# A change to a kernel

A Trainium2 kernel in raw Bass. Each change is traced through the code before it is run; then its result is given, and at the end why.

## The inputs

From the reference program:

~~~python
D_MODEL = 1024
BATCH = 1
SEQ = 256
DEPTH = 2
GLA_HEADS = 4
GLA_DK = 64
GLA_DV = 128
GLA_KEY = GLA_HEADS * GLA_DK
GLA_VAL = GLA_HEADS * GLA_DV
GATE_RANK = 16
GATE_NORMALIZER = 16.0
CHUNK = 64
CONV_CH = 512
CONV_WIDTH = 31
MIX_WIDTH = GLA_VAL + CONV_CH
IN_COLS = 2 * GLA_KEY + 2 * GLA_VAL + GATE_RANK + 2 * CONV_CH
D_FF = 2816
N_EXPERTS = 8
TOP_K = 2
N_DENSE = (DEPTH + 1) // 2
N_MOE = DEPTH // 2
EPS = 1e-6
kernel_name = "hybrid_gla_conformer_moe_trunk"
_drawn_inputs = setup_inputs
def setup_inputs(seed: int = 0) -> dict:
    key = jax.random.key(seed)
    ks = jax.random.split(key, 24)
    f32 = jnp.float32
    nrm = lambda k, s, sc: jax.random.normal(k, s, f32) * sc
    D = D_MODEL
    return {
        "x": jax.random.normal(ks[0], (BATCH, SEQ, D), f32),
        "ln1_w": 1.0 + nrm(ks[1], (DEPTH, D), 0.02),
        "w_in": nrm(ks[2], (DEPTH, D, IN_COLS), D ** -0.5),
        "w_gate_up": nrm(ks[3], (DEPTH, GATE_RANK, GLA_KEY), GATE_RANK ** -0.5),
        "b_gate": nrm(ks[4], (DEPTH, GLA_KEY), 0.1),
        "gla_norm_w": 1.0 + nrm(ks[5], (DEPTH, GLA_DV), 0.02),
        "conv_w": nrm(ks[6], (DEPTH, CONV_WIDTH, CONV_CH), CONV_WIDTH ** -0.5),
        "conv_b": nrm(ks[7], (DEPTH, CONV_CH), 0.02),
        "cn_w": 1.0 + nrm(ks[8], (DEPTH, CONV_CH), 0.02),
        "cn_b": nrm(ks[9], (DEPTH, CONV_CH), 0.02),
        "w_out": nrm(ks[10], (DEPTH, MIX_WIDTH, D), MIX_WIDTH ** -0.5),
        "ln2_w": 1.0 + nrm(ks[11], (DEPTH, D), 0.02),
        "wd_gate": nrm(ks[12], (N_DENSE, D, D_FF), D ** -0.5),
        "wd_up": nrm(ks[13], (N_DENSE, D, D_FF), D ** -0.5),
        "wd_down": nrm(ks[14], (N_DENSE, D_FF, D), D_FF ** -0.5),
        "w_router": nrm(ks[15], (N_MOE, D, N_EXPERTS), D ** -0.5),
        "we_gate": nrm(ks[16], (N_MOE, N_EXPERTS, D, D_FF), D ** -0.5),
        "we_up": nrm(ks[17], (N_MOE, N_EXPERTS, D, D_FF), D ** -0.5),
        "we_down": nrm(ks[18], (N_MOE, N_EXPERTS, D_FF, D), D_FF ** -0.5),
        "final_norm_w": 1.0 + nrm(ks[19], (D,), 0.02),
    }
def setup_inputs(seed=0):
    import zlib
    import numpy as np
    out = dict(_drawn_inputs(seed))
    spreads = {}
    factors = {}
    for name, (base, spread) in spreads.items():
        noise = np.random.default_rng([zlib.crc32(name.encode()), seed]).standard_normal(out[name].shape)
        drawn = base * np.exp(spread * noise) if base else spread * noise
        out[name] = __import__('jax').numpy.asarray(drawn.astype(out[name].dtype))
    for name, factor in factors.items():
        out[name] = (out[name] * factor).astype(out[name].dtype)
    return out
~~~

## The kernel

This version passes the check below. Parts that the changes do not touch are left out, as marked.

~~~python
from contextlib import ExitStack
import concourse.bass as bass
from concourse import mybir
F32 = mybir.dt.float32
F32R = mybir.dt.float32r
I32 = mybir.dt.int32
U8 = mybir.dt.uint8
ALU = mybir.AluOpType
ACT = mybir.ActivationFunctionType
AX = mybir.AxisListType.X
P = 128
UNIT = 2048
RAW = 11
RING = 6
# ... lines 15 to 17 left out
def trunk(nc, x, ln1_w, w_in, w_gate_up, b_gate, gla_norm_w, conv_w, conv_b, cn_w, cn_b, w_out,
          ln2_w, wd_gate, wd_up, wd_down, w_router, we_gate, we_up, we_down, final_norm_w, out):
    _, T, D = x.shape
    L, _, IN_COLS = w_in.shape
    RANK, KEY = w_gate_up.shape[1:]
    DV = gla_norm_w.shape[1]
    TAPS, CH = conv_w.shape[1:]
    VAL = w_out.shape[1] - CH
    HEADS = VAL // DV
    DK = KEY // HEADS
    FF = wd_gate.shape[2]
    NE = w_router.shape[2]
    TT, KD, CT, KT = T // P, D // P, CH // P, KEY // P
    HALF = D // 2
    assert (T, D, DK, DV, KEY, L) == (256, 1024, 64, P, 256, 2) and FF % 512 == 256 and NE == 8
    OFF_V, OFF_G = 2 * KEY, 2 * KEY + VAL
    OFF_R = OFF_G + VAL
# ... lines 35 to 75 left out
    with ctx:
        def sem(name):
            return ctx.enter_context(nc.semaphore(name))
        def on(stack):
            return lambda name, shape, dt=F32: stack.enter_context(nc.sbuf_tensor(name, shape, dt))
        sb = on(ctx)
        s_raw = ExitStack()
        raw = [on(s_raw)(f"raw{i}", [P, UNIT]) for i in range(RAW)]
        s_raw.close()
        w_lo = [sb(f"w_lo{i}", [P, UNIT], F32R) for i in range(RAW)]
        w_hi = sb("w_hi", [P, RING, UNIT], F32R)
        X = sb("X", [P, TT, D])
# ... lines 88 to 90 left out
        ident = sb("ident", [P, P])
        ones = sb("ones", [P, P])
        masks = sb("masks", [P, 8, P], U8)
        taps = sb("taps", [P, L, TAPS, CT])
        NPV = KT + 3 * CT + 1
# ... lines 96 to 98 left out
        wgu = sb("wgu", [RANK, L, KEY])
# ... lines 100 to 113 left out
        tap_rows = sc("tap_rows", [P, L, P])
        pv_rows = sc("pv_rows", [P, P])
        gr_raw = sc("gr_raw", [P, L, KD, RANK])
        rt_raw = sc("rt_raw", [P, KD, NE])
# ... lines 118 to 173 left out
        before = se("before", [P, P])
        slot_no = se("slot_no", [P, P])
        s4.close()
        YB = ctx.enter_context(nc.psum_tensor("YB", [P, 4, 512], F32))
        WBS = ctx.enter_context(nc.psum_tensor("WBS", [P, 4, 512], F32))
        WB = [WBS[:, i, :] for i in range(4)]
        raw_ready = [sem(f"raw_ready{i}") for i in range(RAW)]
        x_ready = [sem(f"x_ready{t}") for t in range(TT)]
        first_lnw_ready = sem("first_lnw_ready")
# ... lines 183 to 188 stand in the diff
        h_turned, t_hi_ready, t_lo_ready = sem("h_turned"), sem("t_hi_ready"), sem("t_lo_ready")
        tile_done = sem("tile_done")
        added = sem("added")
        half_done, half_added, x_turned, xT_ready = sem("half_done"), sem("half_added"), sem("x_turned"), sem("xT_ready")
        gr_done, gr_copied, logit_done = (sem(s) for s in ("gr_done", "gr_copied", "logit_done"))
        cgate_ready, cu_ready, pads_ready = (sem(s) for s in ("cgate_ready", "cu_ready", "pads_ready"))
        diag_ready, diag_used = sem("diag_ready"), sem("diag_used")
        conv_step = [sem(f"conv_step{c}") for c in range(CT)]
        gate_abs, gate_exp, gate_ln, gate_min, gate_sub, cum_ready = (sem(s) for s in ("gate_abs", "gate_exp", "gate_ln", "gate_min", "gate_sub", "cum_ready"))
        qk_ready, v_ready = sem("qk_ready"), sem("v_ready")
        dif_ready, decay_ready, qkE_ready, level_done, level_read = (sem(s) for s in (
            "dif_ready", "decay_ready", "qkE_ready", "level_done", "level_read"))
        coarse_read = sem("coarse_read")
        o_done, o_squared, o_summed, o_rooted, o_inverted, og_ready, o_gated, o_turned, mix_hi, mix_lo = (sem(s) for s in (
            "o_done", "o_squared", "o_summed", "o_rooted", "o_inverted", "og_ready", "o_gated", "o_turned", "mix_hi", "mix_lo"))
        c_summed, c_centred, c_squared, c_varied, c_rooted, c_inverted, c_scaled, c_silu, c_hi, c_lo = (sem(s) for s in (
            "c_summed", "c_centred", "c_squared", "c_varied", "c_rooted", "c_inverted", "c_scaled", "c_silu", "c_hi", "c_lo"))
        dgate_ready, dact_ready, dT_hi_ready, dT_lo_ready = (sem(s) for s in ("dgate_ready", "dact_ready", "dT_hi_ready", "dT_lo_ready"))
        counts_done, xs_half_ready, xs_lo_half_ready = sem("counts_done"), sem("xs_half_ready"), sem("xs_lo_half_ready")
        y_half_done, end_hi, end_lo, end_scaled, end_root = (sem(s) for s in ("y_half_done", "end_hi", "end_lo", "end_scaled", "end_root"))
        d_turned = sem("d_turned")
        logits_done, route_step, lead_exp, choice_ready, places_done, meta_ready, lead_ready = (sem(s) for s in (
            "logits_done", "route_step", "lead_exp", "choice_ready", "places_done", "meta_ready", "lead_ready"))
        cur_ready, sel_ready, gathered, xs_hi_ready, xs_lo_ready = (sem(s) for s in (
            "cur_ready", "sel_ready", "gathered", "xs_hi_ready", "xs_lo_ready"))
        picked_ready = sem("picked_ready")
        egate_ready, eact_ready, eT_done, eT_hi_ready, eT_lo_ready = (sem(s) for s in (
            "egate_ready", "eact_ready", "eT_done", "eT_hi_ready", "eT_lo_ready"))
        y_hi_ready, y_lo_ready, scattered, quad_added, selT_done, selT_ready = (sem(s) for s in (
            "y_hi_ready", "y_lo_ready", "scattered", "quad_added", "selT_done", "selT_ready"))
        out_stored = sem("out_stored")
        h_stored, rows_ready_at, xg_ready, xg_turned = sem("h_stored"), sem("rows_ready_at"), sem("xg_ready"), sem("xg_turned")
        rows_taken = sem("rows_taken")
# ... lines 222 to 224 left out
        SUM_AT = [16, 30]
        zeros_stored, y_stored, y_loaded, y_summed, dest_ready = (sem(s) for s in (
            "zeros_stored", "y_stored", "y_loaded", "y_summed", "dest_ready"))
        block = ctx.enter_context(nc.Block())
        LEVELS = [P, 64, 32, 16, 8, 4, 2, 1, 0]
# ... lines 230 to 244 stand in the diff
            return WB[TURN_BANKS[j][q]]
        def o_banks(k):
            return WBS[:, k:k + 2, :].rearrange("p a c -> p (a c)")
        def slot_use(n):
            return n % RAW, n // RAW + 1
        def hi_slot(n):
            return (n - MOE0) % (RING if n < MOE0 else MOE_RING)
        def hi_before(n):
            return n - (RING if n < MOE0 + MOE_RING else MOE_RING)
        wg_v = we_gate[0].rearrange("e (k p) f -> e p k f", p=P)
        wu_v = we_up[0].rearrange("e (k p) f -> e p k f", p=P)
# ... lines 256 to 267 stand in the diff
                    sp.dma_start(lnw[:], ln1_w[0].partition_broadcast(P)).then_inc(first_lnw_ready, 16)
            def load(n, src, k):
                slot, _ = slot_use(n)
                if n >= RAW:
                    sp.wait_ge(unit_used, used(n - RAW))
                sp.dma_start(raw[slot][:].rearrange("p (k c) -> p k c", k=k), src).then_inc(raw_ready[slot], 16)
            def load_mixer(l):
# ... lines 275 to 286 stand in the diff
            n = DENSE0
            for c in range(CHUNKS + 1):
                if c < CHUNKS:
                    load(n, wd_gate[0, :, 256 * c:256 * (c + 1)].rearrange("(k p) f -> p k f", p=P), 8)
# ... lines 291 to 296 left out
            def load_expert(e, item):
                for u, (what, c, part) in enumerate(plan):
                    slot, _ = slot_use(MOE0 + u)
                    sp.wait_ge(unit_used, item * N_FF + (MOE0 + u - RAW + 1))
                    if what == "down":
                        k0 = 4 * c + 2 * part
                        src, k = wd_v[e, :, k0:k0 + 2, :], 2
                    else:
                        w = wg_v if what == "gate" else wu_v
                        if c < EC - 1:
                            src, k = w[e, :, 4 * part:4 * part + 4, 512 * c:512 * (c + 1)], 4
                        else:
                            src, k = w[e, :, :, 512 * c:FF], 8
                    sp.dma_start(raw[slot][:].rearrange("p (k c) -> p k c", k=k), src).then_inc(raw_ready[slot], 16)
            sp.wait_ge(unit_used, used(MOE0 - RAW))
            for e in range(NE):
                load_expert(e, e)
            sp.wait_ge(meta_ready, 1)
# ... lines 315 to 319 left out
            for t in range(TT):
                sp.wait_ge(normed, 4 * TT + [1, 3][t])
                sp.dma_start(out[0, P * t:P * (t + 1), :], h[:, t, :]).then_inc(out_stored, 16)
            sp.wait_ge(out_stored, 16 * TT)
        norm_weights = [ln1_w[0], ln2_w[0], ln1_w[1], ln2_w[1], final_norm_w]
        @block.gpsimd
        def _(pool):
            steps = [0]
            def step(ins):
                steps[0] += 1
                ins.then_inc(pool_step, 1)
                pool.wait_ge(pool_step, steps[0])
# ... lines 332 to 409 left out
        def _(act):
            def hi(n, item=None):
                slot, use = slot_use(n)
                if item is None:
                    act.wait_ge(raw_ready[slot], 16 * use)
                    if hi_before(n) >= 0:
                        act.wait_ge(unit_used, used(hi_before(n)))
                else:
                    act.wait_ge(raw_ready[slot], item * (16 * N_FF // RAW) + 16 * use)
                    act.wait_ge(unit_used, item * N_FF + (n - MOE_RING + 1))
                act.activation(w_hi[:, hi_slot(n), :], raw[slot][:], ACT.Copy).then_inc(hi_ready, 1)
# ... lines 421 to 428 left out
            def turned(j, t):
                for g in range(2):
                    q = 2 * t + g
                    act.wait_ge(h_turned, 4 * j + q + 1)
                    act.activation(t_hi[:, 4 * g:4 * g + 4, P * t:P * (t + 1)], turn_bank(j, q).rearrange("p (k t) -> p k t", k=4),
                                   ACT.Copy).then_inc(t_hi_ready, 1)
# ... lines 435 to 442 left out
            def mixer(l):
                b = BASE[l]
                def decays(n):
                    Dif = Difs[:, n % 2]
                    act.wait_ge(dif_ready, 8 * l + n + 1)
                    if n == 0:
                        act.activation(Dif[:, :, 0:P], Dif[:, :, 0:P], ACT.Exp, scale=1.0 / 16.0)
                        act.activation(Dif[:, :, P:T], cum[:, :, P:T], ACT.Exp, scale=1.0 / 16.0).then_inc(decay_ready, 1)
                    else:
                        act.activation(Dif, Dif, ACT.Exp, scale=1.0 / 16.0).then_inc(decay_ready, 1)
                def v_half(g):
                    after_unit(number_of(l, f"V{g}"))
                    act.activation(v[:, :, 256 * g:256 * (g + 1)], in_bank(f"V{g}").rearrange("p (t c) -> p t c", t=TT),
                                   ACT.Copy).then_inc(v_ready, 1)
                def coarse(n):
# ... lines 458 to 461 left out
                    for r in range(2):
                        bank = YB[:, 2 * (n % 2) + r, :]
                        if n == 0:
                            act.activation(attx[:, r].rearrange("p a i -> p (a i)"), bank[:, 0:2 * P], ACT.Copy).then_inc(coarse_read, 1)
                            continue
                        for p0 in range(0, P, 2 * s):
                            act.activation(att[p0:p0 + s, r, :, p0 + s:p0 + 2 * s],
                                           bank.rearrange("p (a i) -> p a i", i=P)[p0:p0 + s, :, p0 + s:p0 + 2 * s],
                                           ACT.Copy).then_inc(coarse_read, 1)
                def conv_gate(g):
# ... lines 472 to 474 left out
                    if g == 0 and l:
                        act.wait_ge(c_silu, CT * l)
                    act.activation(cgate, in_bank(f"CB{g}").rearrange("p (c t) -> p c t", c=2),
                                   ACT.Sigmoid).then_inc(cgate_ready, 1)
                made = [0]
                def diagonals(count):
                    for c, w in PE_CONV[made[0]:made[0] + count]:
# ... lines 482 to 484 left out
                        act.activation(diag[:, made[0] % DIAGS, :], ident[:], ACT.Copy, scale=taps[:, l, w, c:c + 1]).then_inc(diag_ready, 1)
# ... lines 486 to 492 left out
                for k in range(KT):
                    act.activation(Difs[:, 0, k, :], YB[:, 1, T * k:T * (k + 1)], ACT.Abs,
                                   bias=pv[:, l, PV_BG + k:PV_BG + k + 1]).then_inc(gate_abs, 1)
                act.wait_ge(gate_abs, KT * (l + 1))
# ... lines 497 to 503 left out
                decays(0)
                decays(1)
                hi(b + 7)
                diagonals(DIAGS)
                after_unit(number_of(l, "Q"))
                act.activation(qk[:, 1].rearrange("p k t -> p (k t)"), in_bank("Q"), ACT.Copy, scale=DK ** -0.5).then_inc(qk_ready, 1)
                after_unit(number_of(l, "K"))
# ... lines 511 to 530 stand in the diff
                hi(b + 13)
                diagonals(3)
                decays(7)
                diagonals(6)
                preload(ACT.Silu)
# ... lines 536 to 548 left out
                act.activation(t_hi[:, 0:HEADS, :].rearrange("p h t -> p (h t)"), o_banks(0), ACT.Copy,
                               scale=pv[:, l, PV_GN:PV_GN + 1]).then_inc(mix_hi, 1)
                act.wait_ge(diag_used, len(PE_CONV) * (l + 1))
                act.activation(acc[:, 3, :], WB[3][:, 0:T], ACT.Identity, bias=pv[:, l, PV_CB + 3:PV_CB + 4]).then_inc(conv_step[3], 1)
# ... lines 553 to 558 left out
                for j in range(2):
                    act.wait_ge(c_scaled, 2 * l + j + 1)
                    for c in (2 * j, 2 * j + 1):
                        act.activation(c_sq.rearrange("p (c t) -> p c t", c=CT)[:, c, :], acc[:, c, :], ACT.Silu,
                                       scale=pv[:, l, PV_CW + c:PV_CW + c + 1], bias=pv[:, l, PV_CBB + c:PV_CBB + c + 1]).then_inc(c_silu, 1)
                    act.wait_ge(c_silu, CT * l + 2 * (j + 1))
# ... lines 565 to 578 stand in the diff
                act.activation(gr_hi[:, l], gr_raw[:, l], ACT.Copy).then_inc(small_hi, 1)
            hi(1)
            hi(2)
            hi(3)
            mixer(0)
# ... lines 584 to 591 left out
            def dense_turn(c, n_free):
# ... lines 593 to 598 left out
                act.activation(dT_hi[:, c % 2].rearrange("p f t -> p (f t)"), YB[:, 0, :] if c == 0 else dact[:], ACT.Copy).then_inc(dT_hi_ready, 1)
# ... lines 600 to 623 left out
            for g in range(2):
                act.wait_ge(gathered, g + 1)
                act.activation(xs_hi[:, 4 * g:4 * g + 4, :], YB[:, 2 + g, :].rearrange("p (k j) -> p k j", k=4), ACT.Copy).then_inc(
                    [xs_half_ready, xs_hi_ready][g], 1)
            def xs_half(g, count):
                act.wait_ge(xg_turned, count)
                act.activation(xs_hi[:, 4 * g:4 * g + 4, :], WB[2 * g].rearrange("p (k j) -> p k j", k=4), ACT.Copy).then_inc(
                    [xs_half_ready, xs_hi_ready][g], 1)
            def y_part():
                act.activation(y_hi, YB[:, 0:2, :].rearrange("p a c -> p (a c)"), ACT.Copy, scale=slot_gate[:]).then_inc(y_hi_ready, 1)
            def expert(i, prev, stored=True):
                preload(ACT.Silu)
                for u in range(N_FF):
# ... lines 637 to 647 left out
                    for c in range(EC):
                        if TURN[c] + 2 == u:
                            act.wait_ge(eT_done, i * EC + (c + 1))
                            w = 4 if c < EC - 1 else 2
                            act.activation(eT_hi[:, 0:w, :], YB[:, 3, 0:P * w].rearrange("p (f t) -> p f t", f=w), ACT.Copy).then_inc(eT_hi_ready, 1)
# ... lines 653 to 689 left out
        def _(dve):
            def lo(n, item=None):
                slot, _ = slot_use(n)
                if item is None:
                    dve.wait_ge(hi_ready, n + 1)
                else:
                    dve.wait_ge(hi_ready, item * N_FF + (n + 1))
                dve.tensor_tensor(w_lo[slot][:], raw[slot][:], w_hi[:, hi_slot(n), :].bitcast(F32), ALU.subtract).then_inc(lo_ready, 1)
            def normalize(j, t):
                m = TT * j + t + 1
                dve.wait_ge(rooted, m)
                dve.reciprocal(rstd[:, t:t + 1], rstd[:, t:t + 1]).then_inc(inverted, 1)
                dve.wait_ge(inverted, m)
                if t == 0:
                    dve.wait_ge(lnw_ready if j else first_lnw_ready, 16 * max(j, 1))
                dve.scalar_tensor_tensor(out=h[:, t, :], in0=X[:, t, :], scalar=rstd[:, t:t + 1], in1=lnw[:],
                                         op0=ALU.mult, op1=ALU.mult).then_inc(normed, 1)
            def turned(j, t):
                for g in range(2):
                    q = 2 * t + g
                    dst = (slice(None), slice(4 * g, 4 * g + 4), slice(P * t, P * (t + 1)))
                    dve.wait_ge(t_hi_ready, 4 * j + q + 1)
                    dve.tensor_tensor(t_lo[dst], turn_bank(j, q).rearrange("p (k t) -> p k t", k=4), t_hi[dst].bitcast(F32),
                                      ALU.subtract).then_inc(t_lo_ready, 1)
# ... lines 714 to 727 left out
            def mixer(l):
# ... lines 729 to 735 left out
                def conv(count):
                    for c, w in DVE_CONV[done[0]:done[0] + count]:
                        if w == 0:
                            dve.wait_ge(cu_ready, 2 * l + c // 2 + 1)
                            dve.tensor_scalar(acc[:, c, :], cu[:, c, 0:T], taps[:, l, 0, c:c + 1],
                                              pv[:, l, PV_CB + c:PV_CB + c + 1], ALU.mult, ALU.add).then_inc(conv_step[c], 1)
                        else:
                            dve.wait_ge(conv_step[c], STEPS[c] * l + w)
                            dve.scalar_tensor_tensor(out=acc[:, c, :], in0=cu[:, c, w:w + T], scalar=taps[:, l, w, c:c + 1],
                                                     in1=acc[:, c, :], op0=ALU.mult, op1=ALU.add).then_inc(conv_step[c], 1)
                    done[0] += count
                def differences(n):
                    s = LEVELS[n]
                    Dif = Difs[:, n % 2]
                    if n == 0:
                        dve.wait_ge(cum_ready, l + 1)
                    if n >= 2:
                        dve.wait_ge(qkE_ready, 8 * l + n - 1)
                    if s == P:
                        dve.tensor_tensor(Dif[:, :, 0:P], cum[:, :, P - 1:P].broadcast_to([P, KT, P]), cum[:, :, 0:P],
                                          ALU.subtract).then_inc(dif_ready, 1)
                        return
                    nb = KT * T // (2 * s)
                    blocks = cum[:].rearrange("p k (b s) -> p (k b) s", s=2 * s)
                    dst = Dif.rearrange("p k (b s) -> p (k b) s", s=2 * s)
                    ref = blocks[:, :, s - 1:s].broadcast_to([P, nb, s])
                    dve.tensor_tensor(dst[:, :, 0:s], ref, blocks[:, :, 0:s], ALU.subtract)
                    dve.tensor_tensor(dst[:, :, s:], blocks[:, :, s:], ref, ALU.subtract).then_inc(dif_ready, 1)
                def halves(a, step, s):
                    return bass.AP(a.tensor, a.offset, [list(a.ap[0]), [step + s, 2], [2 * s, KT * T // (2 * s)], [1, s]])
                def decayed(n):
                    s = LEVELS[n]
                    dve.wait_ge(decay_ready, 8 * l + n + 1)
                    if n == 0:
                        dve.wait_ge(qk_ready, 2 * (l + 1))
                    if n >= 2:
                        dve.wait_ge(level_done, 9 * l + n - 1)
                    dve.tensor_tensor(halves(qkE[n % 2], KT * T, s), halves(qk[:], KT * T, s), halves(Difs[:, n % 2], 0, s),
                                      ALU.mult).then_inc(qkE_ready, 1)
# ... lines 775 to 787 left out
                if l == 0:
                    dve.wait_ge(turned_rows, L + 1)
                    dve.tensor_copy(taps[:].rearrange("p l w c -> p (l w c)"), YB[:, 2, 0:L * TAPS * CT])
                    ln_at = L * (TAPS * CT + NPV)
                    dve.wait_ge(small_ready, 16 * (L + 2))
                    dve.tensor_tensor(rt[:], rt_raw[:], YB[:, 2, ln_at:ln_at + KD].unsqueeze(2).broadcast_to([P, KD, NE]),
                                      ALU.mult).then_inc(router_ready, 1)
                    dve.tensor_copy(pv[:].rearrange("p l c -> p (l c)"),
                                    YB[:, 2, L * TAPS * CT:L * (TAPS * CT + NPV)]).then_inc(params_ready, 1)
# ... lines 797 to 799 left out
                dve.tensor_copy(gr_t, YB[0:RANK, 0, 0:T]).then_inc(gr_copied, 1)
                if l == 0:
                    lo(b + 2)
                    lo(b + 3)
                    lo(b + 4)
                lo(b + 5)
                dve.wait_ge(logit_done, l + 1)
                dve.wait_ge(gate_abs, KT * (l + 1))
                for k in range(KT):
                    ins = dve.tensor_scalar(cum[:, k, :], YB[:, 1, T * k:T * (k + 1)], pv[:, l, PV_BG + k:PV_BG + k + 1], 0.0,
# ... lines 810 to 813 left out
                dve.tensor_tensor(cum[:], cum[:], Difs[:, 0], ALU.subtract).then_inc(gate_sub, 1)
                dve.wait_ge(gate_sub, l + 1)
                if l == 0:
                    dve.wait_ge(pool_step, 4)
                for k in range(KT):
                    for t in range(TT):
                        c = cum[:, k, P * t:P * (t + 1)]
                        ins = dve.tensor_tensor_scan(c, ones[:], c, 0.0, ALU.mult, ALU.add)
                ins.then_inc(cum_ready, 1)
                differences(0)
# ... lines 824 to 860 stand in the diff
                level_read_out(6)
                conv(3)
                level_read_out(7)
                conv(3)
                level_read_out(8)
                lo(b + 13)
                conv(10)
                dve.wait_ge(o_squared, l + 1)
                dve.tensor_reduce(o_ss[:], o_sq.rearrange("p (a c) -> p a c", c=DV), AX, ALU.add).then_inc(o_summed, 1)
                conv(4)
# ... lines 871 to 881 left out
                conv(6)
                dve.wait_ge(mix_hi, l + 1)
                dve.scalar_tensor_tensor(out=t_lo[:, 0:HEADS, :].rearrange("p h t -> p (h t)"),
                                         in0=o_banks(0), scalar=pv[:, l, PV_GN:PV_GN + 1],
                                         in1=t_hi[:, 0:HEADS, :].rearrange("p h t -> p (h t)").bitcast(F32),
                                         op0=ALU.mult, op1=ALU.subtract).then_inc(mix_lo, 1)
                conv(len(DVE_CONV))
                dve.wait_ge(conv_step[3], l + 1)
                dve.wait_ge(conv_step[2], (BY_VECTOR + 1) * l + BY_VECTOR)
                dve.tensor_tensor(acc[:, 2, :], acc[:, 2, :], WB[3][:, T:2 * T], ALU.add).then_inc(conv_step[2], 1)
                lo(b + N_MIX)
                dve.wait_ge(c_summed, l + 1)
                dve.scalar_tensor_tensor(out=acc[:], in0=WB[2][:, 0:T].unsqueeze(1).broadcast_to([P, CT, T]), scalar=-1.0 / CH,
# ... lines 895 to 901 left out
                for j in range(2):
                    chans = slice(HEADS + 2 * j, HEADS + 2 * j + 2)
                    dve.wait_ge(c_hi, 2 * l + j + 1)
                    dve.tensor_tensor(t_lo[:, chans, :], c_sq.rearrange("p (c t) -> p c t", c=CT)[:, 2 * j:2 * j + 2, :],
# ... lines 906 to 914 stand in the diff
                dve.tensor_tensor(gr_lo[:, l], gr_raw[:, l], gr_hi[:, l].bitcast(F32), ALU.subtract).then_inc(small_lo, 1)
            lo(1)
            mixer(0)
            d0 = DENSE0
            seam(1, DENSE0 - 1)
            lo(d0 + 2)
# ... lines 921 to 926 left out
            def dense_turn(c):
                dve.wait_ge(dT_hi_ready, c + 1)
                dve.tensor_tensor(dT_lo[:, c % 2].rearrange("p f t -> p (f t)"), YB[:, 0, :] if c == 0 else dact[:],
                                  dT_hi[:, c % 2].rearrange("p f t -> p (f t)").bitcast(F32), ALU.subtract).then_inc(dT_lo_ready, 1)
# ... lines 931 to 933 left out
            for c in range(CHUNKS):
                while done < gate_at[c] + RING - d0:
                    lo(d0 + done)
# ... lines 937 to 955 left out
            for half in range(2):
# ... lines 957 to 960 left out
                part = X[:, 1, HALF * half:HALF * (half + 1)]
                dve.tensor_tensor(part, part, YB[:, 2 + half, :], ALU.add).then_inc([half_added, added][half], 1)
# ... lines 963 to 1042 left out
            def xs_part(count):
                for g, ready in enumerate((xs_half_ready, xs_hi_ready)):
                    half = slice(4 * g, 4 * g + 4)
# ... lines 1046 to 1048 left out
            def add_quad(r, count, bank):
                t, half = divmod(r, 2)
# ... lines 1051 to 1054 left out
            for g, ready in enumerate((xs_half_ready, xs_hi_ready)):
                half = slice(4 * g, 4 * g + 4)
# ... lines 1057 to 1093 left out
            def expert(i, prev, stored=True):
                for u in range(N_FF):
# ... lines 1096 to 1106 left out
                    for c in range(EC):
                        if TURN[c] + 2 == u:
                            dve.wait_ge(eT_hi_ready, i * EC + (c + 1))
                            w = 4 if c < EC - 1 else 2
                            dve.tensor_tensor(eT_lo[:, 0:w, :], YB[:, 3, 0:P * w].rearrange("p (f t) -> p f t", f=w),
                                              eT_hi[:, 0:w, :].bitcast(F32), ALU.subtract).then_inc(eT_lo_ready, 1)
# ... lines 1113 to 1140 left out
            for half in range(2):
                cols = slice(HALF * half, HALF * (half + 1))
                dve.wait_ge(end_hi, half + 1)
                dve.scalar_tensor_tensor(out=y_lo[:, cols], in0=YB[:, half, :], scalar=slot_gate[:], in1=y_hi[:, cols].bitcast(F32),
                                         op0=ALU.mult, op1=ALU.subtract).then_inc(end_lo, 1)
            for n, r in enumerate((0, 1, 2, 3)):
                t, half = divmod(r, 2)
# ... lines 1148 to 1159 left out
        def _(pe):
            def unit(n, item=None):
                if item is None:
                    pe.wait_ge(hi_ready, n + 1)
                    pe.wait_ge(lo_ready, n + 1)
                else:
                    pe.wait_ge(hi_ready, item * N_FF + (n + 1))
                    pe.wait_ge(lo_ready, item * N_FF + (n + 1))
                return w_hi[:, hi_slot(n), :], w_lo[n % RAW][:]
            def channels_unit(n, bank, between=None):
                hi, lo = (w.rearrange("p (k c) -> p k c", k=KD) for w in unit(n))
                for f in range(2):
# ... lines 1172 to 1174 left out
                    for k in range(KD):
                        cols = slice(P * f, P * (f + 1))
                        pe.matmul(dst, lo[:, k, cols], t_hi[:, k, :], start=(k == 0), stop=False)
                        pe.matmul(dst, hi[:, k, cols], t_hi[:, k, :], start=False, stop=False)
                        ins = pe.matmul(dst, hi[:, k, cols], t_lo[:, k, :], start=False, stop=(k == KD - 1))
                ins.then_inc(unit_used, 1)
            def narrow(dst, small_hi_part, small_lo_part, j):
                for k in range(KD):
                    if k in (0, 4):
                        turned(j, 2 + k // 4)
                    pe.matmul(dst, small_lo_part[:, k, :], t_hi[:, k, :], start=(k == 0), stop=False)
                    pe.matmul(dst, small_hi_part[:, k, :], t_hi[:, k, :], start=False, stop=False)
# ... lines 1187 to 1195 stand in the diff
                    pe.matmul(dst, t_hi[:, k, tok], hi[:, k, :], start=(k == 0), stop=False)
                    pe.matmul(dst, t_hi[:, k, tok], lo[:, k, :], start=False, stop=False)
                    ins = pe.matmul(dst, t_lo[:, k, tok], hi[:, k, :], start=False, stop=(k == KD - 1))
                if t == TT - 1:
                    ins.then_inc(unit_used, 1)
# ... lines 1201 to 1203 left out
            def down_half(n, a_hi, a_lo, k0, t, first=False, last=False, between=None):
                hi, lo = (w.rearrange("p (k c) -> p k c", k=2) for w in unit(n))
                tok = slice(P * t, P * (t + 1))
                for k in range(2):
                    if k and between is not None:
                        between()
                    for a, w, s, e in ((a_hi, hi, True, False), (a_hi, lo, False, False), (a_lo, hi, False, True)):
                        for half in range(2):
                            ins = pe.matmul(YB[:, 2 * t + half, :], a[:, k0 + k, tok], w[:, k, HALF * half:HALF * (half + 1)],
# ... lines 1213 to 1217 left out
            def down_unit(n, a_hi, a_lo, k0, first, between=None):
                hi, lo = (w.rearrange("p (k c) -> p k c", k=2) for w in unit(n))
# ... lines 1220 to 1244 left out
            def down_last(n, a_hi, a_lo, k0):
                hi, lo = (w.rearrange("p (k c) -> p k c", k=2) for w in unit(n))
                for half in range(2):
# ... lines 1248 to 1251 left out
                    ins.then_inc([half_done, unit_used][half], 1)
# ... lines 1253 to 1262 left out
            def turn_h(j, t):
                pe.wait_ge(normed, TT * j + t + 1)
                for g in range(2):
                    q = 2 * t + g
                    if q == 2 and j:
                        pe.wait_ge(t_lo_ready, 4 * j + 2)
                    for k in range(4):
                        ins = pe.transpose(turn_bank(j, q)[:, P * k:P * (k + 1)], h[:, t, P * (4 * g + k):P * (4 * g + k + 1)], ident[:])
                    ins.then_inc(h_turned, 1)
            def turned(j, q):
                pe.wait_ge(t_hi_ready, 4 * j + q + 1)
                pe.wait_ge(t_lo_ready, 4 * j + q + 1)
            def mixer(l):
# ... lines 1276 to 1288 left out
                def conv(count):
                    for c, w in PE_CONV[done[0]:done[0] + count]:
                        m = len(PE_CONV) * l + done[0]
                        bank = WB[3][:, 0:T] if c == 3 else WB[3][:, T:2 * T]
                        pe.wait_ge(diag_ready, m + 1)
                        pe.matmul(bank, diag[:, done[0] % DIAGS, :], cu[:, c, w:w + T], start=(w in (0, BY_VECTOR) and (c == 3) == (w == 0)),
                                  stop=(w == TAPS - 1)).then_inc(diag_used, 1)
                        done[0] += 1
                def level(n):
                    if n < 8:
                        pe.wait_ge(qkE_ready, 8 * l + n + 1)
                        src = qkE[n % 2]
                    else:
                        src = qk
                    if 2 <= n < COARSE + 2:
                        pe.wait_ge(coarse_read, COARSE_READS[-1] * l + COARSE_READS[n - 2])
                    elif n >= 2:
                        pe.wait_ge(level_read, 2 * (FINE * l + n - 1 - COARSE))
                    if n == 0:
                        pairs = [(hp, hp, slice(0, P), slice(P, T)) for hp in range(2)]
                    else:
                        pairs = [(2 * t + hp, hp, slice(P * t, P * (t + 1)), slice(P * t, P * (t + 1))) for t in range(TT) for hp in range(2)]
                    for place, hp, js, is_ in pairs:
                        for r in range(2):
                            rows = slice(DK * r, DK * (r + 1))
                            bank = YB[:, 2 * (n % 2) + r, :]
                            ins = pe.matmul(bank[:, P * place:P * (place + 1)], src[rows, 0, hp, js], src[rows, 1, hp, is_],
# ... lines 1316 to 1323 stand in the diff
                    turn_h(2, 1)
                if l == 0:
                    pe.wait_ge(small_hi, L)
                    pe.wait_ge(small_lo, L)
                narrow(YB[0:RANK, 0, 0:T], gr_hi[:, l], gr_lo[:, l], 2 * l).then_inc(gr_done, 1)
# ... lines 1329 to 1343 left out
                level(0)
                pe.wait_ge(cu_ready, 2 * l + 1)
                channels("CA1")
                level(1)
                channels("CB1")
                level(2)
                pe.wait_ge(v_ready, 2 * l + 1)
                tokens("G0")
                level(3)
                pe.wait_ge(cu_ready, 2 * (l + 1))
# ... lines 1354 to 1368 stand in the diff
                for hd in range(HEADS):
                    hp, r = divmod(hd, 2)
                    vs = slice(DV * hd, DV * (hd + 1))
                    pe.matmul(WB[0][:, vs], att[:, r, hp, :], v[:, 0, vs], start=True, stop=True)
# ... lines 1373 to 1379 stand in the diff
                        a = HEADS * t + hd
                        c0 = T * (hd % 2) + P * t
                        ins = pe.transpose(WB[hd // 2][:, c0:c0 + P], o_sq[:, DV * a:DV * (a + 1)], ident[:])
                ins.then_inc(o_turned, 1)
                conv(len(PE_CONV))
                pe.wait_ge(mix_hi, l + 1)
                pe.wait_ge(mix_lo, l + 1)
                def channel_sums():
                    for c in range(CT):
                        pe.wait_ge(conv_step[c], STEPS[c] * (l + 1))
                    for c in range(CT):
                        ins = pe.matmul(WB[2][:, 0:T], ones[:], acc[:, c, :], start=(c == 0), stop=(c == CT - 1))
# ... lines 1392 to 1394 left out
                for c in range(CT):
                    ins = pe.matmul(WB[2][:, T:2 * T], ones[:], c_sq[:, T * c:T * (c + 1)], start=(c == 0), stop=(c == CT - 1))
# ... lines 1397 to 1399 left out
            def turn_params():
                pe.wait_ge(rows_ready, 16 * (6 * L + 1))
                for l in range(L):
                    n = TAPS * CT
# ... lines 1404 to 1410 stand in the diff
            tokens_half(n + 1, WB[2], 0)
            turn_h(1, 1)
            tokens_half(n, WB[0], 1, 1)
            tokens_half(n + 1, WB[2], 1)
            n += 2
            for c in range(1, CHUNKS):
# ... lines 1417 to 1419 left out
                if c == 1:
                    pe.wait_ge(added, TT)
                    pe.wait_ge(dact_ready, 1)
                    for f in range(2):
                        for t in range(TT):
                            ins = pe.transpose(YB[:, 0, T * f + P * t:T * f + P * (t + 1)],
                                               dact[:, 256 * t + P * f:256 * t + P * (f + 1)], ident[:])
# ... lines 1427 to 1442 left out
            def unread(count):
                hi, _ = unit(MOE0, 0)
# ... lines 1445 to 1458 left out
            pe.matmul(YB[:, 1, NE:2 * NE], ones[:], ch[:, 0, :], start=False, stop=True).then_inc(places_done, 1)
            pe.matmul(WB[2][:, 0:NE], ones[:], ch[:, 0, :], start=True, stop=False)
            pe.matmul(WB[2][:, 0:NE], ones[:], ch[:, 1, :], start=False, stop=True).then_inc(counts_done, 1)
# ... lines 1462 to 1468 left out
            def scatter(r, bank):
                t, half = divmod(r, 2)
# ... lines 1471 to 1483 left out
            def expert(i, prev, stored=True):
                for u, (what, c, part) in enumerate(plan):
# ... lines 1486 to 1488 left out
                    hi, lo = unit(MOE0 + u, i)
                    if what != "down":
                        width, nk = (512, 4) if c < EC - 1 else (256, 8)
                        k0 = 4 * part
                        hi, lo = (w.rearrange("p (k c) -> p k c", k=nk) for w in (hi, lo))
# ... lines 1494 to 1499 left out
                    else:
# ... lines 1501 to 1503 left out
                        hi, lo = (w.rearrange("p (k c) -> p k c", k=2) for w in (hi, lo))
# ... lines 1505 to 1575 left out
~~~

## The check

Each version is built for the chip and then run in the instruction-level simulator with its race detector on. The run must end, and the outputs must be finite and agree with the reference within bounds. A version can fail by a data race, a semaphore race, a deadlock, NaN or inf, wrong values, a read of memory that it has not written, or a refusal by the build. The simulator fills memory that was never written with NaN and refuses most reads of bytes that still belong to an earlier tile.

## Change 1, to the kernel above

~~~diff
--- before.py
+++ after.py
@@ -183,6 +183,7 @@
         rows_ready, lnw_ready = sem("rows_ready"), sem("lnw_ready")
         small_ready = sem("small_ready")
         hi_ready, lo_ready, unit_used = sem("hi_ready"), sem("lo_ready"), sem("unit_used")
+        first_half_hi, first_half_lo = sem("first_half_hi"), sem("first_half_lo")
         pool_step, consts_ready, turned_rows, params_ready = sem("pool_step"), sem("consts_ready"), sem("turned_rows"), sem("params_ready")
         small_hi, small_lo, router_ready = sem("small_hi"), sem("small_lo"), sem("router_ready")
         squared, rooted, inverted, normed = sem("squared"), sem("rooted"), sem("inverted"), sem("normed")
@@ -230,15 +231,15 @@
         COARSE, FINE = 3, 6
         COARSE_READS = [2, 4, 8]
         PV_BG, PV_CB, PV_CW, PV_CBB, PV_GN = 0, KT, KT + CT, KT + 2 * CT, KT + 3 * CT
-        BY_VECTOR = 19
-        EARLY = 18
+        BY_VECTOR = 27
+        EARLY = 20
         DVE_CONV = [(c, w) for w in range(EARLY) for c in (0, 1)]
         for w in range(max(TAPS - EARLY, BY_VECTOR)):
             DVE_CONV += [(c, w + EARLY) for c in (0, 1) if w + EARLY < TAPS] + [(2, w)] * (w < BY_VECTOR)
         PE_CONV = [(3, w) for w in range(TAPS)] + [(2, w) for w in range(BY_VECTOR, TAPS)]
         STEPS = [TAPS, TAPS, BY_VECTOR + 1, 1]
         IN_BANK = {"V0": 0, "V1": 3, "CA0": 1, "CB0": 2, "CA1": 1, "CB1": 2, "G0": 0, "G1": 1}
-        TURN_BANKS = [[0, 1, 1, 2], [0, 1, 1, 3], [0, 1, 1, 2], [0, 1, 2, 3]]
+        TURN_BANKS = [[0, 1, 2, 3], [0, 1, 1, 3], [0, 1, 1, 2], [0, 1, 2, 3]]
         def in_bank(name):
             return YB[:, 2 + "QK".index(name), :] if name in "QK" else WB[IN_BANK[name]]
         def turn_bank(j, q):
@@ -256,12 +257,6 @@
         wd_v = we_down[0].rearrange("e (k p) n -> e p k n", p=P)
         @block.sync
         def _(sp):
-            def small(l):
-                sp.dma_start(gr_raw[:, l], w_in[l, :, OFF_R:OFF_R + RANK].rearrange("(k p) c -> p k c", p=P)).then_inc(small_ready, 16)
-                sp.dma_start(tap_rows[0:TAPS * CT, l, :], conv_w[l].rearrange("w (c p) -> (w c) p", p=P)).then_inc(rows_ready, 16)
-                for src, at0, k in ((b_gate, PV_BG, KT), (conv_b, PV_CB, CT), (cn_w, PV_CW, CT), (cn_b, PV_CBB, CT), (gla_norm_w, PV_GN, 1)):
-                    r = l * NPV + at0
-                    sp.dma_start(pv_rows[r:r + k, :], src[l].rearrange("(c p) -> c p", p=P)).then_inc(rows_ready, 16)
             for t in range(TT):
                 sp.dma_start(X[:, t, :], x[0, P * t:P * (t + 1), :]).then_inc(x_ready[t], 16)
                 if t == 0:
@@ -275,12 +270,6 @@
                 for j, name in enumerate(ORDER[l]):
                     c0 = IN_AT[name]
                     load(BASE[l] + j, w_in[l, :, c0:c0 + 256].rearrange("(k p) c -> p k c", p=P), 8)
-                    if l == 0 and j == 0:
-                        for layer in range(L):
-                            small(layer)
-                        sp.dma_start(pv_rows[L * NPV:L * NPV + KD, :], ln2_w[1].rearrange("(k p) -> k p", p=P)).then_inc(rows_ready, 16)
-                        sp.dma_start(wgu[:], w_gate_up.rearrange("l r c -> r l c")).then_inc(small_ready, 16)
-                        sp.dma_start(rt_raw[:], w_router[0].rearrange("(k p) e -> p k e", p=P)).then_inc(small_ready, 16)
                 for i, j in enumerate([0, 1, 2, 3]):
                     load(BASE[l] + N_IN + i, w_out[l, 256 * j:256 * (j + 1), :].rearrange("(k p) n -> p k n", p=P), 2)
             load_mixer(0)
@@ -511,20 +500,20 @@
                 act.activation(qk[:, 0].rearrange("p k t -> p (k t)"), in_bank("K"), ACT.Copy).then_inc(qk_ready, 1)
                 act.wait_ge(pads_ready, 3 * (l + 1))
                 v_half(0)
+                hi(b + 8)
                 decays(2)
-                hi(b + 8)
                 v_half(1)
+                hi(b + 9)
                 coarse(0)
-                hi(b + 9)
                 decays(3)
+                hi(b + 10)
                 coarse(1)
-                hi(b + 10)
-                decays(4)
+                hi(b + 11)
                 preload(ACT.Sigmoid)
                 conv_gate(1)
                 preload(ACT.Exp)
+                decays(4)
                 coarse(2)
-                hi(b + 11)
                 decays(5)
                 hi(b + 12)
                 decays(6)
@@ -565,14 +554,27 @@
                     act.activation(t_hi[:, HEADS + 2 * j:HEADS + 2 * j + 2, :], c_sq.rearrange("p (c t) -> p c t", c=CT)[:, 2 * j:2 * j + 2, :],
                                    ACT.Copy).then_inc(c_hi, 1)
                 hi(b + N_MIX + 1)
+            def small(l):
+                act.dma_start(gr_raw[:, l], w_in[l, :, OFF_R:OFF_R + RANK].rearrange("(k p) c -> p k c", p=P)).then_inc(small_ready, 16)
+                act.dma_start(tap_rows[0:TAPS * CT, l, :], conv_w[l].rearrange("w (c p) -> (w c) p", p=P)).then_inc(rows_ready, 16)
+                for src, at0, k in ((b_gate, PV_BG, KT), (conv_b, PV_CB, CT), (cn_w, PV_CW, CT), (cn_b, PV_CBB, CT), (gla_norm_w, PV_GN, 1)):
+                    r = l * NPV + at0
+                    act.dma_start(pv_rows[r:r + k, :], src[l].rearrange("(c p) -> c p", p=P)).then_inc(rows_ready, 16)
             act.wait_ge(pool_step, 3)
             preload(ACT.Sqrt)
             act.wait_ge(x_ready[0], 16)
             square(0, 0)
-            turned(0, 0)
+            for layer in range(L):
+                small(layer)
+            act.dma_start(pv_rows[L * NPV:L * NPV + KD, :], ln2_w[1].rearrange("(k p) -> k p", p=P)).then_inc(rows_ready, 16)
+            act.dma_start(wgu[:], w_gate_up.rearrange("l r c -> r l c")).then_inc(small_ready, 16)
+            act.dma_start(rt_raw[:], w_router[0].rearrange("(k p) e -> p k e", p=P)).then_inc(small_ready, 16)
             act.wait_ge(x_ready[1], 16)
             square(0, 1)
-            hi(0)
+            turned(0, 0)
+            act.wait_ge(raw_ready[0], 16)
+            act.activation(w_hi[:, hi_slot(0), 0:UNIT // 2], raw[0][:, 0:UNIT // 2], ACT.Copy).then_inc(first_half_hi, 1)
+            act.activation(w_hi[:, hi_slot(0), UNIT // 2:], raw[0][:, UNIT // 2:], ACT.Copy).then_inc(hi_ready, 1)
             turned(0, 1)
             act.wait_ge(small_ready, 16 * (L + 2))
             for l in range(L):
@@ -824,37 +826,37 @@
                 differences(1)
                 lo(b + 6)
                 conv_input(0)
-                conv(6)
+                conv(10)
                 lo(b + 7)
-                conv(12)
+                conv(8)
                 decayed(0)
                 decayed(1)
+                differences(2)
+                differences(3)
+                conv(8)
+                lo(b + 8)
+                decayed(2)
+                differences(4)
+                lo(b + 9)
                 conv(4)
-                differences(2)
-                lo(b + 8)
-                conv(4)
-                differences(3)
-                lo(b + 9)
-                decayed(2)
+                decayed(3)
+                differences(5)
                 conv(6)
                 lo(b + 10)
-                decayed(3)
-                differences(4)
                 conv(4)
                 conv_input(1)
+                decayed(4)
+                differences(6)
                 lo(b + 11)
-                decayed(4)
-                differences(5)
-                conv(3)
+                conv(10)
                 level_read_out(3)
                 decayed(5)
-                differences(6)
-                conv(3)
+                differences(7)
+                conv(4)
+                lo(b + 12)
                 level_read_out(4)
-                lo(b + 12)
                 decayed(6)
-                differences(7)
-                conv(3)
+                conv(4)
                 level_read_out(5)
                 decayed(7)
                 conv(4)
@@ -906,9 +908,12 @@
                                       t_hi[:, chans, :].bitcast(F32), ALU.subtract).then_inc(c_lo, 1)
                 lo(b + N_MIX + 1)
             normalize(0, 0)
+            normalize(0, 1)
             turned(0, 0)
-            normalize(0, 1)
-            lo(0)
+            for half, made, ready in ((0, first_half_hi, first_half_lo), (1, hi_ready, lo_ready)):
+                part = slice(UNIT // 2 * half, UNIT // 2 * (half + 1))
+                dve.wait_ge(made, 1)
+                dve.tensor_tensor(w_lo[0][:, part], raw[0][:, part], w_hi[:, hi_slot(0), part].bitcast(F32), ALU.subtract).then_inc(ready, 1)
             turned(0, 1)
             dve.wait_ge(small_hi, L)
             for l in range(L):
@@ -1187,9 +1192,17 @@
                     ins = pe.matmul(dst, small_hi_part[:, k, :], t_lo[:, k, :], start=False, stop=(k == KD - 1))
                 return ins
             def tokens_half(n, bank, t, j=None):
-                hi, lo = (w.rearrange("p (k c) -> p k c", k=KD) for w in unit(n))
+                if n == 0 and t == 0:
+                    hi, lo = w_hi[:, hi_slot(0), :].rearrange("p (k c) -> p k c", k=KD), w_lo[0][:].rearrange("p (k c) -> p k c", k=KD)
+                else:
+                    hi, lo = (w.rearrange("p (k c) -> p k c", k=KD) for w in unit(n))
                 dst = bank[:, 256 * t:256 * (t + 1)]
                 for k in range(KD):
+                    if n == 0 and t == 0 and k == 0:
+                        pe.wait_ge(first_half_hi, 1)
+                        pe.wait_ge(first_half_lo, 1)
+                    if n == 0 and t == 0 and k == 4:
+                        unit(n)
                     tok = slice(P * t, P * (t + 1))
                     if j is not None and k in (0, 4):
                         turned(j, 2 * t + k // 4)
@@ -1316,8 +1329,12 @@
                                             start=True, stop=True)
                     ins.then_inc(level_done, 1)
                 if l == 0:
-                    turn_h(0, 0)
-                    turn_h(0, 1)
+                    for t, count in ((0, 12), (1, 2)):
+                        for _ in range(count):
+                            pe.matmul(YB[:, 3, 0:P], ident[:], ones[:], start=True, stop=True)
+                        turn_h(0, t)
+                    for _ in range(3):
+                        pe.matmul(YB[:, 3, 0:P], ident[:], ones[:], start=True, stop=True)
                 tokens_tile("V0", 0, 2 * l)
                 if l:
                     tokens_tile("V1", 0)
@@ -1354,15 +1371,15 @@
                 tokens("G1")
                 level(4)
                 pe.wait_ge(v_ready, 2 * (l + 1))
+                conv(3)
+                level(5)
+                conv(3)
+                level(6)
+                conv(3)
+                level(7)
+                conv(3)
+                level(8)
                 conv(4)
-                level(5)
-                conv(4)
-                level(6)
-                conv(4)
-                level(7)
-                conv(4)
-                level(8)
-                conv(6)
                 pe.wait_ge(coarse_read, COARSE_READS[-1] * (l + 1))
                 pe.wait_ge(level_read, 2 * FINE * (l + 1))
                 pe.wait_ge(og_ready, 2 * (l + 1))
@@ -1373,7 +1390,7 @@
                     pe.matmul(WB[1][:, vs], attx[:, r, hp, :], v[:, 0, vs], start=True, stop=False)
                     ins = pe.matmul(WB[1][:, vs], att[:, r, 2 + hp, :], v[:, 1, vs], start=False, stop=True)
                 ins.then_inc(o_done, 1)
-                conv(16)
+                conv(14)
                 pe.wait_ge(o_gated, l + 1)
                 for hd in range(HEADS):
                     for t in range(TT):
@@ -1404,7 +1421,7 @@
                     pe.transpose(YB[:, 2, n * l:n * (l + 1)], tap_rows[0:n, l, :], ident[0:n, 0:n]).then_inc(turned_rows, 1)
                 m = L * NPV + KD
                 pe.transpose(YB[:, 2, L * n:L * n + m], pv_rows[0:m, :], ident[0:m, 0:m]).then_inc(turned_rows, 1)
-            pe.wait_ge(pool_step, 2)
+            pe.wait_ge(pool_step, 4)
             mixer(0)
             n = DENSE0
             tokens_half(n, WB[0], 0, 1)
~~~

### Trace

1. Hunks in order.
 - Semaphores `first_half_hi`, `first_half_lo` are added.
 - `BY_VECTOR` 19→27, `EARLY` 18→20, and `TURN_BANKS[0]` becomes [0,1,2,3] (WB banks).
 - The `small` DMAs (`gr_raw`, `tap_rows`, `pv_rows`, `wgu`, `rt_raw`) leave SP and go to the ACT queue.
 - ACT mixer: `hi`, `decays`, `coarse`, `conv_gate(1)` reordered.
 - ACT start: `square(0,1)` ahead of `turned(0,0)`, `hi(0)` in two halves.
 - DVE mixer: `conv`, `differences`, `decayed`, `lo` reordered.
 - DVE start: `normalize(0,1)` ahead of `turned(0,0)`, `lo(0)` in halves.
 - PE: `tokens_half` waits on halves; 12+2+3 extra matmuls into `YB[:, 3, 0:P]`; `conv` counts 3,3,3,3,4,14; `pool_step` wait 2→4.

2. Transposed input. `turn_h` waits for `t_lo_ready` only `if q == 2 and j`, so j=0 has no such wait. Previously `normed >= 2` came after DVE's `turned(0, 0)`, which protected bank 1 shared by q=1 and q=2. Now `normed` reaches 2 before `turned(0,0)`. Does q=2 overwrite unread data? The row [0,1,2,3] gives q=2 bank WB2 and q=3 bank WB3, so nothing is shared. V0 writes WB0 only after `turned(j, 0)`, which waits for both t_hi and t_lo. `narrow` waits for q=2 and q=3 before the later units that use WB1, WB2 and WB3. The removed order is replaced by separate banks.

3. Start-up cycle? ACT: `square(0,0)`, `square(0,1)`, then `turned(0,0)` waits `h_turned >= 1`. DVE: two normalizes on `rooted` 1 and 2, then `t_hi_ready`. PE: transposes on `normed` 1 and 2. Each wait is met by something earlier in every queue. The body of `square` is left out. `lnw` is waited at t=0.

4. Halves of unit 0. `raw[0]` and `w_lo[0]` have the same bytes. ACT writes `w_hi` 0:1024, then 1024:2048. DVE's first subtract waits `first_half_hi` and writes bytes of columns 0:1024, while ACT may still be reading columns 1024:2048: disjoint. The second waits `hi_ready >= 1`. On PE, k=0..3 covers columns 256k up to 1023, guarded by both first-half semaphores; at k=4 `unit(n)` waits `hi_ready` and `lo_ready` 1. Each total still rises by exactly one, so `n + 1` for unit 1 means what it meant. Each new semaphore has one increment, so no ambiguity.

5. Moved DMAs. `small_ready` receives 2 + `wgu` + `rt_raw` = 4 DMAs = 64 = `16 * (L + 2)`. `rows_ready` gets 6 per layer plus 1 = 13, matching `16 * (6 * L + 1)`. All readers need the full count, so partial completion cannot satisfy them. The Trainium skill page on DMA allows plain copies from ACT (HWDGE). ACT issues them before its own wait on `small_ready`, so no self-block.

6. Extra matmuls. Operands `ident`, `ones` are fp32 in SBUF; the output is 128 fp32 columns of one bank. Is `ones` written? DVE waits `pool_step` 4 in layer 0 before its scan reads `ones`, and PE now waits 4 as well. YB3 is next used for K, written later by PE and beginning its own group; the Trainium skill's TensorE page says matmuls complete in program order. Nobody reads YB3 in between.

7. Convolution lists. DVE_CONV: 40 early entries, then 22 + 27 = 49, total 89. PE_CONV: 31 + 4 = 35. `(2, 0)` is at index 42 and waits `cu_ready` 2l+2, which DVE's `conv_input(1)` presumably supplies (body left out). Before it: 10+8+8+4+6+4 = 40, below 42, so no self-deadlock. `start` is true for (3,0) and (2,27), false for (3,27). The c=3 group is complete before c=2's start clears the bank bits. `STEPS[2]` = 28 = 27 + the final add; the wait `28l + 27` fits.

8. Differences and decays. `differences(n)` waits `qkE_ready` 8l+n-1. Order: d0 d1, decayed0 decayed1, d2 d3 (needs 2), decayed2, d4 (3), decayed3, d5 (4), decayed4, d6 (5), decayed5, d7 (6). Each is supplied earlier on DVE. The overwritten `Difs` half was consumed. `decayed(n)` still waits for `level(n-2)` before reusing `qkE[n%2]`.

9. Cross-engine cycle?
 - DVE `lo(b+8)` needs `hi(b+8)`, now before `decays(2)`, and that needs unit b+2 used, ahead of level 0.
 - `lo(b+9)` precedes `decayed(3)`; `hi(b+9)` needs b+3 and only follows `decays(2)` and `v_half(1)`.
 - `hi(b+10)` follows `coarse(0)`, `decays(3)`; level 0 and d3 are already issued.
 - `hi(b+11)` follows `coarse(1)`, needing level 1, before PE's CB1.
 - `conv_gate(1)` needs CB1, unit b+7, made by `lo(b+7)` early on. DVE's `conv_input(1)` then proceeds.
 - `decays(4)` needs d4, which follows `decayed(2)`: level 0 and decays 2. `coarse(2)` needs level 2, which needs `coarse_read` 2 and `decayed(2)`. Level 4 needs `coarse_read` 8 = 2+2+4 and `decayed(4)`.
 - `level_read_out(3)` precedes level 5's wait for 2; `hi(b+12)` needs CA1 used. `decays(5)`, (6), (7) find their differences made.
 No cycle among printed lines, for either layer.

10. Diagonals. After `diagonals(DIAGS)`, ACT's `diagonals(3)` is taken here to need up to 3 used; PE's `conv(3)` before level 5 gives exactly 3, and that does not depend on `decays(7)`. `diagonals(6)` needs 9, reached before level 7, whose `decays(7)` is already ahead. PE has used 3+3+3+3+4 = 16 before waiting for `og_ready`, against 22 before. The reuse wait and `DIAGS` stand in lines left out, as would any further ACT diagonals between `preload(ACT.Silu)` and the gates; more than seven there before og could block. Later, 30 of 35 leaves five, as 38 of 43 did.

11. Activation tables. `conv_gate(1)` stays between Sigmoid and Exp preloads, and `decays(4)` follows Exp. Copies are unaffected by the order.

12. Weighing. No printed line shows a fault. The riskiest new access is PE's q=2 transpose without a wait, closed by `TURN_BANKS = [[0, 1, 2, 3], ...`; the half-tile read is closed by the k==0 and k==4 waits. The remaining risk is the hidden diagonal schedule. The forecast is that the version passes.

Verdict before the run: it passes the check (chance of passing: 80 in 100).

### Result

The version passed the check.

## Why change 1 passed

A near version deadlocked:

~~~text
DeadlockException: Deadlock detected!
simulate(): machine quiescent with 8 timeline(s) still parked — deadlock:
  Core 0: DVE waits for an instruction of its own.
  The program has branches, so an instruction said to be still to come may never run.
  Core 0: DVE is stuck at I-3360 (TensorScalarPtr, kernel.py:742): cu_ready (Sem146) is 1 and must be >= 2. DVE I-3365 (TensorTensor, kernel.py:735) would add 1, but comes 3 instructions after this wait, on the same engine; 2 more instructions would add to it.
[cut]
~~~

From that version to this one:

~~~diff
--- before.py
+++ after.py
@@ -233,5 +233,5 @@
         PV_BG, PV_CB, PV_CW, PV_CBB, PV_GN = 0, KT, KT + CT, KT + 2 * CT, KT + 3 * CT
         BY_VECTOR = 27
-        EARLY = 18
+        EARLY = 20
         DVE_CONV = [(c, w) for w in range(EARLY) for c in (0, 1)]
         for w in range(max(TAPS - EARLY, BY_VECTOR)):
~~~

The easiest place to break is the DVE queue around `conv_input(1)`. For `(2, 0)`, `conv` executes `dve.wait_ge(cu_ready, 2 * l + c // 2 + 1)`, which is 2 in layer 0. The message shows that the missing increment comes from a later instruction on DVE itself.

The reordered counts before `conv_input(1)` are 10+8+8+4+6+4 = 40, so entries 0 to 39 are taken. With `EARLY = 20` the list opens with 40 entries of channels 0 and 1, then `(0, 20)`, `(1, 20)`, and `(2, 0)` at index 42. It is reached only after `conv_input(1)`.

In the near version `EARLY = 18` gives 36 early entries and puts `(2, 0)` at index 38, inside the 40. DVE then stops at I-3360 with `cu_ready` 1, needing 2, while I-3365 behind it would add 1. The kernel before the change also had 18, but took only 6+12+4+4+6+4 = 36 entries first, so index 38 stayed behind.

The deciding rule comes from the code and the message: an in-order queue cannot pass a wait that only its own later instruction meets. The start-up reorder is kept safe separately by `[0, 1, 2, 3]`, which gives each transposed quarter its own bank; its removal was not run.

On a chip. No chip run of this version is shown, and a pass in the simulator leaves that open.

The trace in hindsight. The forecast was right. Step 7 decided it: 40 entries before `conv_input(1)` against index 42 for `(2, 0)`. Step 7 took the increment from a left-out body, "presumably supplies"; the near run's message confirms that DVE adds to `cu_ready` after the wait. Step 3 leaned on the left-out body of `square`, and step 10 on `DIAGS` and unseen diagonals; the pass settles both for the simulator. Step 12 named the q=2 transpose as the riskiest access, while the near run's failure lay in the margin of two entries that step 7 had counted.

To carry over. When a change alters both the order of a work list and how many entries one engine takes before producing an input, find the index of the first entry that waits for that input and compare it with the summed counts ahead of the producer.
